# A change to a kernel

A Trainium2 kernel in Tile for eight cores. Each change is traced through the code before it is run; then its result is given, and at the end why.

## The inputs

From the reference program:

~~~python
D_MODEL = 1024
BATCH = 1
SEQ = 1024
DEPTH = 1
N_META = 16
CHUNK = 128
META_PAD = (-N_META) % CHUNK
RET_HEADS = 8
RET_DK = 64
RET_DV = 128
RET_QK_W = RET_HEADS * RET_DK
RET_V_W = RET_HEADS * RET_DV
MLA_HEADS = 8
MLA_Q_RANK = 384
MLA_KV_RANK = 256
MLA_NOPE = 64
MLA_ROPE = 32
MLA_DV = 64
MLA_QK = MLA_NOPE + MLA_ROPE
D_FF = ((-(-8 * D_MODEL // 3) + 255) // 256) * 256
ROPE_BASE = 10000.0
RMS_EPS = 1e-6
GN_EPS = 1e-5
SPLIT_SIZES = (RET_QK_W, RET_QK_W, RET_V_W, RET_V_W, MLA_Q_RANK, MLA_KV_RANK, MLA_ROPE, D_MODEL, D_MODEL)
SPLIT_IDX = tuple(int(s) for s in np.cumsum(SPLIT_SIZES)[:-1])
D_IN = int(sum(SPLIT_SIZES))
kernel_name = "hybrid_retention_mla_gated_encoder"
_drawn_inputs = setup_float32
def setup_float32(seed: int = 0) -> dict:
    key = jax.random.key(0)
    ks = jax.random.split(key, 24)
    f32 = jnp.float32
    def nrm(k, shape, fan_in):
        return jax.random.normal(k, shape, f32) * (fan_in ** -0.5)
    def gain(k, shape):
        return 1.0 + 0.02 * jax.random.normal(k, shape, f32)
    h_idx = jnp.arange(RET_HEADS, dtype=f32)
    gamma = 1.0 - 2.0 ** (-5.0 - h_idx)
    decay_base = jnp.log(-jnp.log(gamma))
    return {
        'x': jax.random.normal(ks[0], (BATCH, SEQ, D_MODEL), f32),
        'meta_tokens': jax.random.normal(ks[1], (N_META, D_MODEL), f32),
        'norm_mix_w': gain(ks[2], (DEPTH, D_MODEL)),
        'w_in': nrm(ks[3], (DEPTH, D_MODEL, D_IN), D_MODEL),
        'ret_decay_fwd': decay_base[None] + 0.05 * jax.random.normal(ks[4], (DEPTH, RET_HEADS), f32),
        'ret_decay_bwd': decay_base[None] + 0.05 * jax.random.normal(ks[5], (DEPTH, RET_HEADS), f32),
        'ret_gn_w': gain(ks[6], (DEPTH, RET_V_W)),
        'w_ret_out': nrm(ks[7], (DEPTH, RET_V_W, D_MODEL), RET_V_W),
        'mla_q_norm_w': gain(ks[8], (DEPTH, MLA_Q_RANK)),
        'w_uq': nrm(ks[9], (DEPTH, MLA_Q_RANK, MLA_HEADS * MLA_QK), MLA_Q_RANK),
        'mla_kv_norm_w': gain(ks[10], (DEPTH, MLA_KV_RANK)),
        'w_uk': nrm(ks[11], (DEPTH, MLA_KV_RANK, MLA_HEADS * MLA_NOPE), MLA_KV_RANK),
        'w_uv': nrm(ks[12], (DEPTH, MLA_KV_RANK, MLA_HEADS * MLA_DV), MLA_KV_RANK),
        'w_mla_out': nrm(ks[13], (DEPTH, MLA_HEADS * MLA_DV, D_MODEL), MLA_HEADS * MLA_DV),
        'w_o': nrm(ks[14], (DEPTH, D_MODEL, D_MODEL), D_MODEL),
        'norm_ffn_w': gain(ks[15], (DEPTH, D_MODEL)),
        'w_ffn_gate': nrm(ks[16], (DEPTH, D_MODEL, D_FF), D_MODEL),
        'w_ffn_up': nrm(ks[17], (DEPTH, D_MODEL, D_FF), D_MODEL),
        'w_ffn_down': nrm(ks[18], (DEPTH, D_FF, D_MODEL), D_FF),
        'norm_final_w': gain(ks[19], (D_MODEL,)),
    }
def setup_float32(seed=0):
    import zlib
    import numpy as np
    out = dict(_drawn_inputs(seed))
    spreads = {}
    factors = {'norm_mix_w': 3.718,
     'ret_gn_w': 7.971,
     'mla_q_norm_w': 8.0,
     'mla_kv_norm_w': 8.0,
     'norm_ffn_w': 12.805,
     'norm_final_w': 8.057}
    for name, (base, spread) in spreads.items():
        noise = np.random.default_rng([zlib.crc32(name.encode()), seed]).standard_normal(out[name].shape)
        drawn = base * np.exp(spread * noise) if base else spread * noise
        out[name] = __import__('jax').numpy.asarray(drawn.astype(out[name].dtype))
    for name, factor in factors.items():
        out[name] = (out[name] * factor).astype(out[name].dtype)
    return out
def setup_inputs():
    return {k: jnp.asarray(v).astype(jnp.bfloat16) for k, v in setup_float32(0).items()}
~~~

## The kernel

This version passes the check below.

~~~python
from contextlib import ExitStack
import numpy as np
import concourse.bass as bass
from concourse import mybir
F32, BF, FP16 = mybir.dt.float32, mybir.dt.bfloat16, mybir.dt.float16
AF, OP, AX = mybir.ActivationFunctionType, mybir.AluOpType, mybir.AxisListType
GROUP = [list(range(8))]
T, D, FF, NM = 1024, 1024, 2816, 16
SC = 96.0 ** -0.5
def input_shard_spec():
    m = ("core_a", "core_b", "hbm")
    return {
        "x": (None, m, None),
        "w_uq": (None, None, m),
        "w_uk": (None, None, m),
        "w_uv": (None, None, m),
        "ret_decay_fwd": (None, m),
        "ret_decay_bwd": (None, m),
        "ret_gn_w": (None, m),
    }
def rope_table(dim):
    half = dim // 2
    inv = (10000.0 ** (-np.arange(half, dtype=np.float32) / half)).astype(np.float32)
    ang = np.arange(T + NM, dtype=np.float32)[:, None] * inv[None, :]
    c, s = np.cos(ang), np.sin(ang)
    return np.stack([c, c], 1), np.stack([-s, s], 1)
def constants():
    rc, rs = rope_table(64)
    mc, ms = rope_table(32)
    ret = np.concatenate([rc[:, 0], rs.reshape(-1, 64)], 1)
    mla = np.concatenate([mc.reshape(-1, 32), ms.reshape(-1, 32)], 1)
    p = np.arange(128)
    pos, neg = np.maximum(p[None] - p[:, None], 0), np.maximum(p[:, None] - p[None], 0)
    cols = np.stack([127 - p, p, p + 1, 128 - p, np.maximum(15 - p, 0), 0 * p, 0 * p, 0 * p], 1)
    dec = np.concatenate([pos, neg, cols], 1).astype(np.float32)
    cs = (np.concatenate([mla[16:, 0:32].T, mla[16:, 32:64].T], 0) * SC).astype(np.float16)
    rot = ret[16:].reshape(8, 128, 96).transpose(1, 0, 2).reshape(128, 768).astype(np.float16)
    return ret[:16].astype(np.float16), mla.astype(np.float32), dec, cs, rot
def kernel(tc, ins, outs):
    nc = tc.nc
    E = mybir.EngineType
    with (
        tc.sbuf_pool(name="sb", bufs=1) as sb,
        tc.psum_pool(name="ps", bufs=1) as ps,
        tc.manual_schedule(engines={E.PE, E.Activation, E.DVE, E.Pool, E.SP}),
    ):
        body(tc, nc, sb, ps, ins, outs[0])
def body(tc, nc, sb, ps, ins, out):
    ret_np, mla_np, dec_np, cs_np, rot_np = constants()
    c_ret = nc.inline_tensor(ret_np, name="c_ret")
    c_mla = nc.inline_tensor(mla_np, name="c_mla")
    c_dec = nc.inline_tensor(dec_np, name="c_dec")
    c_cs = nc.inline_tensor(cs_np, name="c_cs")
    c_rot = nc.inline_tensor(rot_np, name="c_rot")
    c_id16 = nc.inline_tensor(np.eye(128, dtype=np.float16), name="c_id16")
    w_in = ins["w_in"][0].rearrange("(k p) n -> p k n", p=128)
    SYNC = mybir.DependencyInfo(mybir.DependencyClass.Sync, mybir.DependencyReason.DATA)
    flat = lambda ap: ap.rearrange("p t f -> p (t f)")
    v4 = lambda ap: ap.rearrange("p (b t) -> p b t", t=128)
    big = lambda name: ps.tile([128, 2, 512], F32, name=name, tag="big", bufs=2)
    mm = lambda name: ps.tile([128, 512], F32, name=name, tag="mm", bufs=4)
    tr = lambda name: ps.tile([128, 1024], FP16, name=name, tag="mm", bufs=4)
    half = lambda hf: slice(4 * hf, 4 * hf + 4)
    cols = lambda c: slice(512 * c, 512 * c + 512)
    opened, streams = [], []
    def exchange(shared, sems=1):
        if opened:
            opened.pop().__exit__(None, None, None)
        cm = tc.collective(replica_groups=GROUP, shared_outs=shared, sems=sems, stream=len(streams))
        streams.append(cm)
        cc = cm.__enter__()
        opened.append(cm)
        return cc
    bulk = []
    def load(dst, src):
        d = nc.sync.dma_start(out=dst, in_=src)
        if len(bulk) >= 3:
            tc.add_manual_dep(d.ins, bulk[-3].name, SYNC, reason="bounded prefetch")
        bulk.append(d.ins)
        return d
    def behind(d, trig):
        tc.add_manual_dep(d.ins, trig.ins.name, SYNC, reason="behind the exchange")
        return d
    def small(dst, src, eng):
        return eng.dma_start(out=dst, in_=src, allow_slow_non_contiguous=True)
    vec = lambda v, k: v[0].rearrange("(k p) -> p k", p=128)
    x_own = sb.tile([128, D], BF, name="x_own")
    nc.sync.dma_start(out=x_own[:], in_=ins["x"][0])
    id16 = sb.tile([128, 128], FP16, name="id16")
    nc.scalar.dma_start(out=id16[:], in_=c_id16[:, :])
    nw = sb.tile([128, 2, 8], BF, name="nw")
    small(nw[:, 0, :], vec(ins["norm_mix_w"], 8), nc.scalar)
    wh = sb.tile([128, 8, 384], BF, name="wh", tag="wh")
    wc = sb.tile([128, 8, 672], BF, name="wc", tag="W")
    for i in range(4):
        nc.sync.dma_start(out=wc[:, 2 * i:2 * i + 2, :], in_=w_in[:, 2 * i:2 * i + 2, 3072:3744])
    ucall = sb.tile([128, 8, D], FP16, name="ucall", tag="U")
    call = sb.tile([128, 8, 768], FP16, name="call", tag="C")
    oall = sb.tile([128, 8, 64], FP16, name="oall")
    yall = sb.tile([128, 8, 128], FP16, name="yall")
    cc0 = exchange([ucall[:], call[:], oall[:], yall[:]], sems=4)
    pid = nc.partition_id()
    x_meta = sb.tile([16, D], BF, name="x_meta", tag="sA")
    nc.gpsimd.dma_start(out=x_meta[:], in_=ins["meta_tokens"][:, :])
    mrot_own = sb.tile([128, 64], F32, name="mrot_own")
    small(mrot_own[:], c_mla[bass.ds(pid * 128 + 16, 128), :], nc.gpsimd)
    qkw = sb.tile([128, 6], BF, name="qkw")
    small(qkw[:, 0:3], vec(ins["mla_q_norm_w"], 3), nc.sync)
    small(qkw[:, 3:5], vec(ins["mla_kv_norm_w"], 2), nc.sync)
    small(qkw[:, 5:6], ins["ret_gn_w"][0].rearrange("(p o) -> p o", o=1), nc.sync)
    wuq = sb.tile([128, 3, 96], BF, name="wuq")
    small(wuq[:], ins["w_uq"][0].rearrange("(k p) n -> p k n", p=128), nc.sync)
    wukv = sb.tile([128, 2, 128], BF, name="wukv")
    small(wukv[:, :, 0:64], ins["w_uk"][0].rearrange("(k p) n -> p k n", p=128), nc.sync)
    small(wukv[:, :, 64:128], ins["w_uv"][0].rearrange("(k p) n -> p k n", p=128), nc.sync)
    for off, base, n in ((0, 0, 64), (64, 512, 64), (128, 1024, 128), (256, 2048, 128)):
        nc.sync.dma_start(out=wh[:, :, off:off + n], in_=w_in[:, :, bass.ds(pid * n + base, n)])
    mrotm = sb.tile([16, 64], F32, name="mrotm")
    nc.sync.dma_start(out=mrotm[:], in_=c_mla[0:16, :])
    qcs = sb.tile([128, T], FP16, name="qcs")
    nc.sync.dma_start(out=qcs[64:128, :], in_=c_cs[:, :])
    nhalf = sb.tile([128, 8], F32, name="nhalf")
    nc.vector.memset(nhalf[:], -0.5)
    ones = sb.tile([128, 128], FP16, name="ones")
    nc.vector.memset(ones[:], 1.0)
    cnat = sb.tile([128, 768], FP16, name="cnat")
    nc.vector.memset(cnat[:, 640:704], 0.0)
    nc.vector.memset(qcs[0:64, :], SC)
    av = sb.tile([128, 9, 65], FP16, name="av")
    nc.vector.memset(av[:, :, 64:65], 1.0)
    ak2 = sb.tile([97, T + NM], FP16, name="ak2")
    nc.vector.memset(ak2[96:97, :], 1.0)
    st = sb.tile([128, 8, 128], F32, name="st", tag="gd")
    nc.vector.memset(st[64:128, 0, :], 0.0)
    cmn = sb.tile([16, 384], FP16, name="cmn")
    nc.vector.memset(cmn[:, 256:320], 0.0)
    def rstd(dst, ms, eps, n=1, p=128):
        tmp = sb.tile([128, 8], F32, name="rtmp", bufs=4)
        nc.vector.tensor_scalar(tmp[:p, :n], ms, 1.0, eps, op0=OP.mult, op1=OP.add)
        return nc.gpsimd.tensor_tensor(dst, tmp[:p, :n], nhalf[:p, :n], op=OP.pow)
    junk = lambda: sb.tile([128, D], BF, name="junk", bufs=1)
    junkv = lambda: sb.tile([128, 512], BF, name="junkv", bufs=1)
    warm = lambda n: [nc.tensor.matmul(pw[:, 0:128], ones[:], ones[:], start=True, stop=True) for _ in range(n)]
    pw = mm("warm")
    warm(34)
    sso = sb.tile([128, 4], F32, name="sso")
    nc.scalar.activation(junk()[:, 0:512], x_own[:, 0:512], AF.Square, scale=1.0 / 32, accum_out=sso[:, 0:1])
    nc.vector.scalar_tensor_tensor(junkv()[:], x_own[:, 512:1024], 1.0 / D, x_own[:, 512:1024], op0=OP.mult, op1=OP.mult, accum_out=sso[:, 1:2])
    nwf = sb.tile([128, 2, 8], F32, name="nwf")
    r_own = sb.tile([128, 2], F32, name="r_own")
    rt = sb.tile([128, 1], F32, name="rt")
    nc.vector.scalar_tensor_tensor(rt[:], sso[:, 0:1], 1e-6, sso[:, 1:2], op0=OP.add, op1=OP.add)
    nc.gpsimd.tensor_tensor(r_own[:, 0:1], rt[:], nhalf[:, 0:1], op=OP.pow)
    nc.vector.tensor_copy(nwf[:, 0, :], nw[:, 0, :])
    dg = sb.tile([128, 128], FP16, name="dg", bufs=2)
    nc.vector.tensor_scalar(dg[:], id16[:], r_own[:, 0:1], None, op0=OP.mult)
    uT = sb.tile([128, 8, 128], FP16, name="uT")
    pto = [mm("pt_own0"), mm("pt_own1")]
    for k in range(8):
        nc.tensor.matmul(pto[k // 4][:, 128 * (k % 4):128 * (k % 4) + 128], x_own[:, 128 * k:128 * k + 128], dg[:], start=True, stop=True)
    nc.vector.tensor_tensor(uT[:, 4:8, :], v4(pto[1][:]), nwf[:, 0, 4:8].unsqueeze(2).to_broadcast((128, 4, 128)), op=OP.mult)
    for k in range(4):
        nc.scalar.activation(uT[:, k, :], pto[0][:, 128 * k:128 * k + 128], AF.Copy, scale=nwf[:, 0, k:k + 1])
    sel = sb.tile([128, 96], FP16, name="sel")
    nc.gpsimd.tensor_copy(sel[:], id16[:, 0:96])
    nc.gpsimd.tensor_copy(sel[96:128, 64:96], id16[96:128, 96:128])
    idn = sb.tile([128, 128], FP16, name="idn")
    nc.gpsimd.tensor_scalar(idn[:], id16[:], -1.0, None, op0=OP.mult)
    def rope(dst, src, cos, sin, shape, eng, dt=F32):
        p, n, h = shape
        a, b = (sb.tile([128, 4 if h == 32 else 1, 2, h], dt, name=f"rope_{i}{h}", bufs=3)[:p, :n] for i in "ab")
        eng.tensor_tensor(a, src, cos, op=OP.mult)
        for i in range(2):
            eng.tensor_tensor(b[:, :, i, :], src[:, :, 1 - i, :], sin[:, :, i, :], op=OP.mult)
        eng.tensor_tensor(dst, a, b, op=OP.add)
    h16 = lambda ap: ap.rearrange("p (n a h) -> p n a h", n=1, a=2)
    pcq, pck = mm("pcq"), mm("pck")
    for k in range(8):
        nc.tensor.matmul(pck[:, 0:288], uT[:, k, :], wc[:, k, 384:672], start=k == 0, stop=k == 7)
        nc.tensor.matmul(pcq[:, 0:384], uT[:, k, :], wc[:, k, 0:384], start=k == 0, stop=k == 7)
    ss = sb.tile([128, 4], F32, name="ss_c")
    rc = sb.tile([128, 4], F32, name="r_c")
    nc.scalar.activation(junk()[:, 0:256], pck[:, 0:256], AF.Square, scale=1.0 / 16, accum_out=ss[:, 1:2])
    nc.scalar.activation(junk()[:, 0:384], pcq[:, 0:384], AF.Square, scale=384.0 ** -0.5, accum_out=ss[:, 0:1])
    rope(h16(cnat[:, 704:736]), h16(pck[:, 256:288]), h16(mrot_own[:, 0:32]), h16(mrot_own[:, 32:64]), (128, 1, 16), nc.vector)
    pow_c = rstd(rc[:, 0:2], ss[:, 0:2], 1e-6, n=2)
    nc.vector.tensor_copy(cnat[:, 736:768], cnat[:, 704:736])
    qkwf = sb.tile([128, 6], F32, name="qkwf")
    nc.vector.tensor_copy(qkwf[:], qkw[:])
    nc.vector.tensor_scalar(cnat[:, 384:640], pck[:, 0:256], rc[:, 1:2], None, op0=OP.mult)
    nc.scalar.activation(cnat[:, 0:384], pcq[:, 0:384], AF.Copy, scale=rc[:, 0:1])
    wuqs = sb.tile([128, 3, 128], FP16, name="wuqs")
    wukvs = sb.tile([128, 2, 128], FP16, name="wukvs")
    nc.scalar.activation(junk()[0:16, :], x_meta[:], AF.Square, scale=1.0 / 32, accum_out=sso[0:16, 3:4])
    rstd(r_own[0:16, 1:2], sso[0:16, 3:4], 1e-6, p=16)
    pack = sb.tile([128, 768], FP16, name="pack")
    ptk, ptq = tr("pt_ck"), tr("pt_cq")
    for j in (3, 4, 5, 0, 1, 2):
        pt = ptq if j < 3 else ptk
        nc.tensor.transpose(pt[:, 128 * (j % 3):128 * (j % 3) + 128], cnat[:, 128 * j:128 * j + 128], id16[:])
    nc.vector.tensor_copy(pack[:, 384:768], ptk[:, 0:384])
    nc.vector.tensor_copy(pack[:, 0:384], ptq[:, 0:384])
    inc = cc0.remote_dma_broadcast_einops(call[:], pack[:], remote_sem=cc0.sems[0], repeat="R p f -> S p R f")
    inc0 = cc0.remote_dma_broadcast_einops(ucall[:], flat(uT[:]), remote_sem=cc0.sems[1], repeat="R p f -> S p R f")
    cc0.wait_inc(cc0.sems[0], inc, acquire=[call[:]], expected_ns=5500)
    cc0.wait_inc(cc0.sems[1], inc0, acquire=[ucall[:]], expected_ns=11000)
    for k in range(3):
        d = nc.gpsimd.tensor_scalar(wuqs[:, k, 0:96], wuq[:, k, :], qkwf[:, k:k + 1], None, op0=OP.mult)
        first_w = first_w if k else d
    nc.gpsimd.tensor_copy(wuqs[:, :, 96:112], wuqs[:, :, 80:96])
    nc.gpsimd.tensor_copy(wuqs[:, :, 112:128], wuqs[:, :, 64:80])
    for k in range(2):
        nc.gpsimd.tensor_scalar(wukvs[:, k, :], wukv[:, k, :], qkwf[:, 3 + k:4 + k], None, op0=OP.mult)
    crotm = sb.tile([16, 96], FP16, name="crotm")
    behind(nc.sync.dma_start(out=crotm[:], in_=c_ret[:, :]), first_w)
    dcy = sb.tile([128, 2], BF, name="dcy")
    for i, key in enumerate(("ret_decay_fwd", "ret_decay_bwd")):
        small(dcy[:, i:i + 1], ins[key][0:1, 0:1].to_broadcast((128, 1)), nc.sync)
    crot = sb.tile([128, 8, 96], FP16, name="crot")
    nc.sync.dma_start(out=crot[:], in_=c_rot.rearrange("p (t f) -> p t f", t=8) if hasattr(c_rot, "rearrange") else c_rot[:, :].rearrange("p (t f) -> p t f", t=8))
    cdec = sb.tile([128, 264], F32, name="cdec")
    nc.sync.dma_start(out=cdec[:], in_=c_dec[:, :])
    def ring(name, k, n, src, at=None):
        at = sb.tile([128, 4096], BF, name=name, tag="ring", bufs=9) if at is None else at
        r = at[:, :k * n].rearrange("p (k n) -> p k n", k=k)
        for h in range(2):
            load(r[:, h * k // 2:(h + 1) * k // 2], src[:, h * k // 2:(h + 1) * k // 2])
        return r
    wg = [ring(f"wg{i}", 8, 512, w_in[:, :, 3744 + 512 * i:4256 + 512 * i]) for i in range(4)]
    wro, wmo, wo = ([ring(f"{key}{i}", 4, D, ins[key][0].rearrange("(k p) n -> p k n", p=128)[:, 4 * i:4 * i + 4, :]) for i in range(n)]
                    for key, n in (("w_ret_out", 2), ("w_mla_out", 1), ("w_o", 2)))
    wf_bc = sb.tile([128, D], BF, name="wf_bc")
    load(wf_bc[:], ins["norm_final_w"].rearrange("(o d) -> o d", o=1).to_broadcast((128, D)))
    small(nw[:, 1, :], vec(ins["norm_ffn_w"], 8), nc.sync)
    FCH = [(512 * i, min(512, FF - 512 * i)) for i in range(6)]
    w_gate = ins["w_ffn_gate"][0].rearrange("(k p) n -> p k n", p=128)
    w_up = ins["w_ffn_up"][0].rearrange("(k p) n -> p k n", p=128)
    w_down = ins["w_ffn_down"][0].rearrange("(k p) n -> p k n", p=128)
    dgm = sb.tile([16, 16], FP16, name="dgm")
    nc.vector.tensor_scalar(dgm[:], id16[0:16, 0:16], r_own[0:16, 1:2], None, op0=OP.mult)
    uTm = sb.tile([128, 8, 16], FP16, name="uTm")
    pt = mm("pt_meta")
    for k in range(8):
        nc.tensor.matmul(pt[:, 16 * k:16 * k + 16], x_meta[:, 128 * k:128 * k + 128], dgm[:], start=True, stop=True)
    nc.vector.tensor_tensor(uTm[:], pt[:, 0:128].rearrange("p (k t) -> p k t", k=8), nwf[:, 0, :].unsqueeze(2).to_broadcast((128, 8, 16)), op=OP.mult)
    pcm = mm("pcm")
    for k in range(8):
        nc.tensor.matmul(pcm[0:16, 0:288], uTm[:, k, :], wc[:, k, 384:672], start=k == 0, stop=k == 7)
    prj = sb.tile([128, 9, 384], FP16, name="prj", tag="P")
    def meta_ret():
        pmm = mm("pmm")
        for k in range(8):
            nc.tensor.matmul(pmm[0:16, 0:256], uTm[:, k, :], wh[:, k, 0:256], start=k == 0, stop=k == 7)
        nc.scalar.copy(prj[0:16, 8, 0:256], pmm[0:16, 0:256])
    nc.scalar.activation(junk()[0:16, 0:256], pcm[0:16, 0:256], AF.Square, scale=1.0 / 16, accum_out=ss[0:16, 2:3])
    rstd(rc[0:16, 2:3], ss[0:16, 2:3], 1e-6, p=16)
    xTo = sb.tile([128, 2, 512], BF, name="xTo")
    def x_transposed():
        for a in range(2):
            ptx = mm("ptx")
            for b in range(4):
                k = 4 * a + b
                nc.tensor.matmul(ptx[:, 128 * b:128 * b + 128], x_own[:, 128 * k:128 * k + 128], id16[:], start=True, stop=True)
            nc.scalar.copy(xTo[:, a, :], ptx[:])
    x_transposed()
    warm(14)
    id32 = sb.tile([128, 128], F32, name="id32")
    nc.gpsimd.tensor_copy(id32[:], id16[:])
    gnh = sb.tile([128, 1], F32, name="gnh")
    nc.gpsimd.tensor_scalar(gnh[:], qkwf[:, 5:6], 0.5, None, op0=OP.mult)
    cmeta = sb.tile([128, 3, 16], FP16, name="cmeta")
    rgt = sb.tile([128, 8, 128], FP16, name="rgt", tag="rgt")
    sg = sb.tile([128, 8, 128], FP16, name="sg", tag="sg")
    qkr = sb.tile([128, 9, 128], FP16, name="qkr")
    qfb = sb.tile([128, 8, 128], FP16, name="qfb", tag="qfb")
    kfb = sb.tile([128, 9, 128], FP16, name="kfb", tag="kfb")
    ed = sb.tile([128, 3], F32, name="ed")
    dm = sb.tile([128, 128], F32, name="dm")
    mask = sb.tile([128, 128], F32, name="mask")
    wv = sb.tile([128, 8], F32, name="wv")
    wks = sb.tile([128, 8], F32, name="wks")
    r4 = lambda ap: ap.rearrange("p t (b h) -> p t b h", b=2)
    def rot(p, t0, n, c, tab, eng):
        ts, cs = slice(t0, t0 + n), slice(c, c + 64)
        rope(r4(qkr[:p, ts, cs]), r4(prj[:p, ts, cs]), tab[:, :, 0:32].unsqueeze(2).to_broadcast((p, n, 2, 32)), r4(tab[:, :, 32:96]), (p, n, 32), eng, FP16)
    def ret_proj(t):
        pm = mm("pm")
        for k in range(8):
            nc.tensor.matmul(pm[:, 0:384], ucall[:, t, 128 * k:128 * k + 128], wh[:, k, :], start=k == 0, stop=k == 7)
        nc.scalar.copy(prj[:, t, :], pm[:, 0:384])
    def decays_a():
        nc.scalar.activation(ed[:, 0:2], dcy[:], AF.Exp)
        nc.gpsimd.tensor_copy(ed[0:64, 2:3], ed[0:64, 0:1])
        nc.gpsimd.tensor_copy(ed[64:128, 2:3], ed[64:128, 1:2])
        for c, e in ((0, 0), (1, 1), (2, 0), (3, 1), (4, 0)):
            nc.gpsimd.tensor_scalar(wv[:, c:c + 1], cdec[:, 256 + c:257 + c], ed[:, e:e + 1], None, op0=OP.mult)
        nc.gpsimd.tensor_scalar(wv[:, 5:6], ed[:, 2:3], 128.0, None, op0=OP.mult)
        nc.vector.tensor_scalar(dm[:], cdec[:, 0:128], ed[:, 0:1], None, op0=OP.mult)
        nc.vector.scalar_tensor_tensor(dm[:], cdec[:, 128:256], ed[:, 1:2], dm[:], op0=OP.mult, op1=OP.add)
    def decays_b():
        nc.scalar.activation(wv[:, 0:6], wv[:, 0:6], AF.Exp, scale=-1.0)
        nc.scalar.activation(mask[:], dm[:], AF.Exp, scale=-1.0)
        nc.gpsimd.tensor_scalar(wks[:, 0:5], wv[:, 0:5], 0.125, None, op0=OP.mult)
        rot(16, 8, 1, 64, crotm[:].unsqueeze(1), nc.gpsimd)
        nc.gpsimd.tensor_scalar(kfb[0:16, 8, 0:64], qkr[0:16, 8, 64:128], wks[0:16, 4:5], None, op0=OP.mult)
    def ret_rot(hf):
        hs = half(hf)
        rot(128, 4 * hf, 4, 64, crot[:, hs], nc.vector)
        for i in range(2):
            nc.vector.tensor_scalar(kfb[:, hs, 64 * i:64 * i + 64], qkr[:, hs, 64:128], wks[:, i:i + 1], None, op0=OP.mult)
        rot(128, 4 * hf, 4, 0, crot[:, hs], nc.gpsimd)
        nc.scalar.activation(rgt[:, hs, :], prj[:, hs, 256:384], AF.Tanh, scale=0.5)
    def ret_q(hf):
        hs = half(hf)
        for i in range(2):
            nc.vector.tensor_scalar(qfb[:, hs, 64 * i:64 * i + 64], qkr[:, hs, 0:64], wv[:, 2 + i:3 + i], None, op0=OP.mult)
        nc.vector.scalar_tensor_tensor(sg[:, hs, :], rgt[:, hs, :], 1.0, prj[:, hs, 256:384], op0=OP.add, op1=OP.mult)
    keys = call[:, :, 640:768]
    aq = sb.tile([128, T], FP16, name="aq")
    aq2 = sb.tile([97, T], FP16, name="aq2")
    mx = sb.tile([128, 8], F32, name="mx")
    mxm = sb.tile([128, 8], F32, name="mxm")
    nm = sb.tile([128, 8], FP16, name="nm")
    on = sb.tile([128, 8, 64], FP16, name="on")
    pTT = []
    rs_o = sb.tile([128, 8], F32, name="rs_o")
    def meta_c():
        nc.vector.tensor_scalar(cmn[:, 0:256], pcm[0:16, 0:256], rc[0:16, 2:3], None, op0=OP.mult)
        rope(h16(cmn[:, 320:352]), h16(pcm[0:16, 256:288]), h16(mrotm[:, 0:32]), h16(mrotm[:, 32:64]), (16, 1, 16), nc.vector)
        nc.vector.tensor_copy(cmn[:, 352:384], cmn[:, 320:352])
    def meta_t():
        pt = tr("pt_cm")
        for j in range(3):
            nc.tensor.transpose(pt[:, 16 * j:16 * j + 16], cmn[:, 128 * j:128 * j + 128], id16[0:16, 0:16])
        nc.vector.tensor_copy(flat(cmeta[:]), pt[:, 0:48])
    def mla_q(hf):
        pq = mm("pq")
        for k in range(3):
            nc.tensor.matmul(pq[:], wuqs[:, k, :], call[:, half(hf), 128 * k:128 * k + 128], start=k == 0, stop=k == 2)
        nc.vector.tensor_tensor(aq[:, cols(hf)], pq[:], qcs[:, cols(hf)], op=OP.mult)
    def mla_k(hf):
        pk = mm("pk")
        for k in range(2):
            nc.tensor.matmul(pk[0:64, :], wukvs[:, k, 0:64], call[:, half(hf), 384 + 128 * k:512 + 128 * k], start=k == 0, stop=k == 1)
        (nc.vector.tensor_copy if hf else nc.scalar.copy)(keys[0:64, half(hf), :], v4(pk[0:64, :]))
    def mla_km():
        pk = mm("pk")
        for k in range(2):
            nc.tensor.matmul(pk[0:64, 0:16], wukvs[:, k, 0:64], cmeta[:, k, :], start=k == 0, stop=k == 1)
        nc.scalar.copy(cmeta[0:64, 2, :], pk[0:64, 0:16])
        pv = mm("pvm")
        for k in range(2):
            nc.tensor.matmul(pv[0:16, 0:64], cmeta[:, k, :], wukvs[:, k, 64:128], start=k == 0, stop=k == 1)
        nc.scalar.copy(av[0:16, 8, 0:64], pv[0:16, 0:64])
    def mla_mm():
        psm = mm("psm")
        for t in range(8):
            nc.tensor.matmul(psm[:, 16 * t:16 * t + 16], aq[:, 128 * t:128 * t + 128], cmeta[:, 2, :], start=True, stop=True)
        nc.vector.reduce_max(out=mxm[:], in_=psm[:, 0:128].rearrange("p (t m) -> p t m", t=8), axis=AX.X)
    def mla_ak2():
        nc.gpsimd.tensor_copy(ak2[0:96, 0:T].rearrange("p (t f) -> p t f", t=8), keys[0:96])
        nc.gpsimd.tensor_copy(ak2[0:96, T:T + NM], cmeta[0:96, 2, :])
    def mla_max(t):
        pS = big("pS")
        for j in range(2):
            nc.tensor.matmul(pS[:, j, :], aq[:, 128 * t:128 * t + 128], keys[:, 4 * j:4 * j + 4, :], start=True, stop=True)
        nc.vector.reduce_max(out=mx[:, t:t + 1], in_=pS[:], axis=AX.XY)
        if t % 4 == 3:
            nc.vector.tensor_tensor(nm[:, half(t // 4)], mx[:, half(t // 4)], mxm[:, half(t // 4)], op=OP.max)
    def mla_sel(hf):
        p2 = mm("p2")
        nc.tensor.matmul(p2[0:96, :], sel[:], aq[:, cols(hf)], start=True, stop=True)
        nc.scalar.copy(aq2[0:96, cols(hf)], p2[0:96, :])
    def mla_row(hf):
        pr = mm("pr")
        for i in range(4):
            t = 4 * hf + i
            nc.tensor.matmul(pr[96:97, 128 * i:128 * i + 128], nm[:, t:t + 1], idn[:], start=True, stop=True)
        nc.vector.tensor_copy(aq2[96:97, cols(hf)], pr[96:97, :])
    def mla_exp(hf, j):
        if j == 0:
            pTT.append(sb.tile([128, 9, 512], FP16, name=f"pT{hf}", tag="W"))
        pS = big("pST")
        for a in range(2):
            kt = 2 * j + a
            nc.tensor.matmul(pS[:, a, :], ak2[0:97, 128 * kt:128 * kt + 128], aq2[:, cols(hf)], start=True, stop=True)
        nc.scalar.activation(pTT[hf][:, 2 * j:2 * j + 2, :], pS[:], AF.Exp)
    def mla_expm(hf):
        pS = mm("pSm")
        nc.tensor.matmul(pS[0:16, :], ak2[0:97, T:T + NM], aq2[:, cols(hf)], start=True, stop=True)
        nc.scalar.activation(pTT[hf][0:16, 8, :], pS[0:16, :], AF.Exp)
    def mla_v():
        pv = mm("pv")
        pvv = pv[:].rearrange("p (t f) -> p t f", t=8)
        for t in range(8):
            for k in range(2):
                nc.tensor.matmul(pvv[:, t, :], call[:, t, 384 + 128 * k:512 + 128 * k], wukvs[:, k, 64:128], start=k == 0, stop=k == 1)
        nc.scalar.copy(av[:, 0:8, 0:64], pvv)
    def mla_pv(hf):
        hs = half(hf)
        po = mm("po")
        pov = po[:, 0:260].rearrange("p (t f) -> p t f", t=4)
        for i in range(4):
            for kt in (8, 0, 1, 2, 3, 4, 5, 6, 7):
                kp = 128 if kt < 8 else 16
                nc.tensor.matmul(pov[:, i, :], pTT[hf][:kp, kt, 128 * i:128 * i + 128], av[:kp, kt, :], start=kt == 8, stop=kt == 7)
        nc.vector.reciprocal(rs_o[:, hs], pov[:, :, 64])
        nc.vector.tensor_tensor(on[:, hs, :], pov[:, :, 0:64], rs_o[:, hs].unsqueeze(2).to_broadcast((128, 4, 64)), op=OP.mult)
    def mla_send():
        inc = cc0.remote_dma_broadcast_einops(oall[:], on[:], remote_sem=cc0.sems[2], rearrange="R p S f -> S p R f")
        cc0.wait_inc(cc0.sems[2], inc, acquire=[oall[:]], expected_ns=2500)
    stb = sb.tile([128, 8, 128], BF, name="stb", tag="sA")
    qT = sb.tile([64, 8, 128], FP16, name="rqT", tag="rqT")
    kT = sb.tile([64, 8, 128], FP16, name="rkT", tag="rkT")
    qfbT = sb.tile([128, 8, 128], FP16, name="qfbT", tag="rqfbT")
    vb = prj[:, :, 128:256]
    smk = sb.tile([128, 8, 128], BF, name="smk")
    yT = sb.tile([128, 8, 128], FP16, name="yT", tag="rkT")
    ygn = sb.tile([128, 8, 128], FP16, name="ygn", tag="rgt")
    yg = sb.tile([128, 8, 128], FP16, name="yg", tag="qfb")
    mv = sb.tile([128, 8, 2], F32, name="mv")
    rs_y = sb.tile([128, 8], F32, name="rs_y")
    nb = sb.tile([128, 8], F32, name="nb")
    pys = [None, None]
    def ret_tr(i):
        src, dst, w = ((qkr[:, 0:8, 0:64], qT, 64), (qkr[:, 0:8, 64:128], kT, 64), (qfb, qfbT, 128))[i]
        pt = tr("pt_r")
        for t in range(8):
            nc.tensor.transpose(pt[0:w, 128 * t:128 * t + 128], src[:, t, :], id16[:])
        if i == 0:
            nc.scalar.activation(flat(dst[:]), pt[0:w, :], AF.Copy, scale=0.125)
        else:
            nc.vector.tensor_copy(flat(dst[:]), pt[0:w, :])
    def ret_state():
        for a in range(2):
            pst = mm("pst")
            pv_ = v4(pst[:])
            for s in range(4 * a, 4 * a + 4):
                if s == 0:
                    nc.tensor.matmul(pv_[0:64, 0, :], kfb[0:16, 8, 0:64], prj[0:16, 8, 128:256], start=True, stop=True)
                    continue
                nc.tensor.matmul(pv_[0:64, s % 4, :], kfb[:, s - 1, 0:64], prj[:, s - 1, 128:256], start=True, stop=True)
                nc.tensor.matmul(pv_[64:128, s % 4, :], kfb[:, 8 - s, 64:128], prj[:, 8 - s, 128:256], start=True, stop=True)
            for s in range(4 * a, 4 * a + 4):
                if s == 0:
                    nc.vector.tensor_copy(st[0:64, 0, :], pv_[0:64, 0, :])
                else:
                    nc.vector.scalar_tensor_tensor(st[:, s, :], st[:, s - 1, :], wv[:, 5:6], pv_[:, s % 4, :], op0=OP.mult, op1=OP.add)
        nc.gpsimd.tensor_copy(stb[0:64], st[0:64])
        nc.scalar.copy(stb[64:128], st[64:128, ::-1, :])
    def ret_score(hf):
        psS = mm("psS")
        for i in range(4):
            t = 4 * hf + i
            nc.tensor.matmul(psS[:, 128 * i:128 * i + 128], kT[:, t, :], qT[:, t, :], start=True, stop=True)
        nc.vector.tensor_tensor(smk[:, half(hf), :], v4(psS[:]), mask[:].unsqueeze(1).to_broadcast((128, 4, 128)), op=OP.mult)
    def ret_y(hf):
        py = pys[hf] = mm("py")
        for i in range(4):
            t = 4 * hf + i
            o = py[:, 128 * i:128 * i + 128]
            nc.tensor.matmul(o, smk[:, t, :], vb[:, t, :], start=True, stop=False)
            nc.tensor.matmul(o, qfbT[:, t, :], stb[:, t, :], start=False, stop=True)
        st6 = sb.tile([128, 4, 6], F32, name="st6", bufs=2)
        for i in range(4):
            t = 4 * hf + i
            nc.vector.bn_stats(st6[:, i, :], py[:, 128 * i:128 * i + 128])
        for i in range(4):
            nc.vector.bn_aggr(mv[:, 4 * hf + i, :], st6[:, i, :])
        rstd(rs_y[:, half(hf)], mv[:, half(hf), 1], 1e-5, n=4)
    def ret_norm(hf):
        hs = half(hf)
        if hf:
            for i in range(4):
                t = 4 * hf + i
                nc.vector.tensor_scalar(ygn[:, t, :], pys[hf][:, 128 * i:128 * i + 128], mv[:, t, 0:1], rs_y[:, t:t + 1], op0=OP.subtract, op1=OP.mult)
            return
        nc.vector.scalar_tensor_tensor(nb[:, hs], mv[:, hs, 0], -1.0, rs_y[:, hs], op0=OP.mult, op1=OP.mult)
        for i in range(4):
            t = 4 * hf + i
            nc.scalar.activation(ygn[:, t, :], pys[hf][:, 128 * i:128 * i + 128], AF.Identity, scale=rs_y[:, t:t + 1], bias=nb[:, t:t + 1])
    def ret_gate(hf):
        hs = half(hf)
        nc.vector.tensor_tensor(yg[:, hs, :], ygn[:, hs, :], sg[:, hs, :], op=OP.mult)
    def ret_send():
        pt = tr("pt_y")
        for t in range(8):
            nc.tensor.transpose(pt[:, 128 * t:128 * t + 128], yg[:, t, :], id16[:])
        nc.vector.tensor_scalar(flat(yT[:]), pt[:], gnh[:], None, op0=OP.mult)
        inc = cc0.remote_dma_broadcast_einops(yall[:], yT[:], remote_sem=cc0.sems[3], rearrange="R p S f -> S p R f")
        cc0.wait_inc(cc0.sems[3], inc, acquire=[yall[:]], expected_ns=2500)
    gt = sb.tile([128, 4, 512], FP16, name="gt")
    pgs = [None] * 4
    def gates(c, part=None):
        if part in (None, 0):
            pgs[c] = mm("pg")
        for b in range(4) if part is None else (2 * part, 2 * part + 1):
            for k in range(8):
                nc.tensor.matmul(pgs[c][:, 128 * b:128 * b + 128], wg[c][:, k, 128 * b:128 * b + 128], uT[:, k, :], start=k == 0, stop=k == 7)
        if part in (None, 1):
            nc.scalar.activation(gt[:, c, :], pgs[c][:], AF.Tanh, scale=0.5)
    def proj(dst, w, src, nk, b0, n):
        for k in range(nk):
            for b in range(n):
                cs = slice(128 * (b0 + b), 128 * (b0 + b) + 128)
                nc.tensor.matmul(dst[:, 128 * b:128 * b + 128], w[k // 4][:, k % 4, cs], src[:, k, :], start=k + b == 0, stop=k + b == nk + n - 2)
    mla_q(0)
    mla_k(0)
    mla_k(1)
    meta_c()
    mla_q(1)
    mla_max(0)
    meta_t()
    mla_max(1)
    mla_v()
    mla_km()
    mla_max(2)
    mla_mm()
    mla_sel(0)
    mla_sel(1)
    mla_max(3)
    mla_ak2()
    ret_proj(0)
    mla_row(0)
    mla_max(4)
    ret_proj(1)
    mla_max(5)
    meta_ret()
    decays_a()
    decays_b()
    ret_proj(2)
    mla_max(6)
    ret_proj(3)
    mla_max(7)
    ret_proj(4)
    ret_rot(0)
    ret_q(0)
    mla_row(1)
    ret_proj(5)
    mla_exp(0, 0)
    ret_proj(6)
    mla_exp(0, 1)
    ret_proj(7)
    spare = sb.tile([128, 2, 4096], BF, name="spareU", tag="U")
    spare = [spare[:, 0, :], spare[:, 1, :], sb.tile([128, 4096], BF, name="spareC", tag="C")[:]]
    wgu, wdn = [], []
    for c, (o, n) in enumerate(FCH):
        wgu.append([ring(f"w{a}{c}", 8, n, w[:, :, o:o + n], spare.pop(0) if spare else None) for a, w in (("gate", w_gate), ("up", w_up))])
    for c in range(6):
        k = min(4, 22 - 4 * c)
        wdn.append(ring(f"wdown{c}", k, D, w_down[:, 4 * c:4 * c + k, :]))
    mla_exp(0, 2)
    ret_rot(1)
    mla_exp(0, 3)
    mla_expm(0)
    ret_tr(1)
    gates(0, 0)
    gates(0, 1)
    ret_state()
    ret_q(1)
    mla_pv(0)
    ret_tr(0)
    ret_tr(2)
    mla_exp(1, 0)
    ret_score(0)
    ret_score(1)
    mla_exp(1, 1)
    ret_y(0)
    ret_y(1)
    mla_exp(1, 2)
    mla_exp(1, 3)
    ret_norm(0)
    gates(1)
    mla_expm(1)
    ret_norm(1)
    ret_gate(0)
    ret_gate(1)
    ret_send()
    mla_pv(1)
    mla_send()
    gates(2)
    gates(3)
    oT = sb.tile([128, 4, 128], FP16, name="oT")
    mb = sb.tile([128, 8, 128], F32, name="mb", tag="gd")
    mT = sb.tile([128, 8, 128], BF, name="mT", tag="rqT")
    gtv = lambda i, b0, n: v4(flat(gt[:, 2 * i:2 * i + 2, :]))[:, b0:b0 + n, :]
    for b0, n in ((0, 4), (4, 4)):
        pyr = mm("pyr")
        proj(pyr, wro, yall, 8, b0, n)
        nc.vector.scalar_tensor_tensor(mb[:, b0:b0 + n, :], gtv(0, b0, n), 1.0, v4(pyr[:, 0:128 * n]), op0=OP.add, op1=OP.mult)
    nc.vector.tensor_copy(nwf[:, 1, :], nw[:, 1, :])
    pt = tr("pt_o")
    for k in range(4):
        nc.tensor.transpose(pt[:, 128 * k:128 * k + 128], flat(oall[:, 2 * k:2 * k + 2, :]), id16[:])
    nc.scalar.copy(flat(oT[:]), pt[:, 0:512])
    for b0, n in ((0, 4), (4, 3), (7, 1)):
        pym = mm("pym")
        proj(pym, wmo, oT, 4, b0, n)
        ma = sb.tile([128, 4, 128], F32, name="ma", tag="g1", bufs=2)[:, 0:n, :]
        nc.vector.scalar_tensor_tensor(ma, gtv(1, b0, n), 1.0, v4(pym[:, 0:128 * n]), op0=OP.add, op1=OP.mult)
        nc.vector.tensor_tensor(mT[:, b0:b0 + n, :], ma, mb[:, b0:b0 + n, :], op=OP.add)
    h2T = sb.tile([128, 8, 128], F32, name="h2T", tag="P")
    u2T = sb.tile([128, 8, 128], BF, name="u2T", tag="sA")
    sqT = sb.tile([128, 8, 128], BF, name="sqT", tag="sg")
    xTv = v4(flat(xTo[:]))
    for b0, n in ((0, 4), (4, 3), (7, 1)):
        ph = mm("ph")
        proj(ph, wo, mT, 8, b0, n)
        bs = slice(b0, b0 + n)
        nc.vector.scalar_tensor_tensor(h2T[:, bs, :], v4(ph[:, 0:128 * n]), 0.5, xTv[:, bs, :], op0=OP.mult, op1=OP.add)
        nc.vector.tensor_tensor(u2T[:, bs, :], h2T[:, bs, :], nwf[:, 1, bs].unsqueeze(2).to_broadcast((128, n, 128)), op=OP.mult)
        nc.scalar.activation(sqT[:, bs, :], h2T[:, bs, :], AF.Square)
    sq = sb.tile([128, 6], F32, name="sq")
    r2 = sb.tile([128, 2], F32, name="r2")
    r2b = sb.tile([128, 128], FP16, name="r2b")
    aT = sb.tile([128, 22, 128], BF, name="aT", tag="W")
    def ffn_half(c, a):
        n = FCH[c][1]
        pg = mm("pgu")
        for k in range(8):
            for b in range(n // 128):
                nc.tensor.matmul(pg[:, 128 * b:128 * b + 128], wgu[c][a][:, k, 128 * b:128 * b + 128], u2T[:, k, :], start=k + b == 0, stop=k + b == 6 + n // 128)
        return pg
    def factor_a():
        pss = big("pss")[:, 0, :]
        for b in range(8):
            nc.tensor.matmul(pss[:, 0:1], sqT[:, b, :], ones[:, 0:1], start=b == 0, stop=b == 7)
        nc.vector.tensor_scalar(sq[:, 5:6], pss[:, 0:1], 1.0 / D, None, op0=OP.mult)
        rstd(r2[:, 0:1], sq[:, 5:6], 1e-6)
        dg2 = sb.tile([128, 128], FP16, name="dg", bufs=2)
        nc.vector.tensor_scalar(dg2[:], id16[:], r2[:, 0:1], None, op0=OP.mult)
        return dg2
    def factor_b(dg2):
        prb = big("prb")[:, 0, :]
        nc.tensor.matmul(prb[:, 0:128], ones[:], dg2[:], start=True, stop=True)
        nc.vector.tensor_copy(r2b[:], prb[:, 0:128])
    h2 = sb.tile([128, D], F32, name="h2", tag="wh")
    def h2_natural():
        ptn = big("ptn")
        for b in range(8):
            nc.tensor.transpose(ptn[:, b // 4, 128 * (b % 4):128 * (b % 4) + 128], h2T[:, b, :], id32[:])
        nc.scalar.copy(h2[:].rearrange("p (a f) -> p a f", a=2), ptn[:])
    for c, (o, n) in enumerate(FCH):
        nb_ = n // 128
        pg = ffn_half(c, 0)
        if c == 0:
            dg2 = factor_a()
            h2_natural()
        pu = ffn_half(c, 1)
        if c == 0:
            factor_b(dg2)
            yfin = sb.tile([128, 8, D], BF, name="yfin", tag="U")
            rall = sb.tile([128, 8, 1], F32, name="rall")
            cc4 = exchange([yfin[:], rall[:]], sems=5)
        rb = r2b[:].unsqueeze(1).to_broadcast((128, nb_, 128))
        g1 = sb.tile([128, 512], F32, name="g1", bufs=2)
        nc.vector.tensor_tensor(v4(g1[:, 0:n]), v4(pg[:, 0:n]), rb, op=OP.mult)
        sl = sb.tile([128, 512], BF, name="sl", bufs=2)
        nc.scalar.activation(sl[:, 0:n], g1[:, 0:n], AF.Silu)
        sr = sb.tile([128, 512], BF, name="sr", bufs=2)
        nc.vector.tensor_tensor(v4(sr[:, 0:n]), v4(sl[:, 0:n]), rb, op=OP.mult)
        nc.vector.tensor_tensor(flat(aT[:, 4 * c:4 * c + nb_, :]), pu[:, 0:n], sr[:, 0:n], op=OP.mult)
    yo = sb.tile([128, D], BF, name="yo", tag="rqfbT")
    h3 = sb.tile([128, D], F32, name="h3", tag="gd")
    KQ = 8
    pd = [big("pd"), big("pd")]
    PIECES = ((0, 384, pd[0][:, 0, 0:384]), (384, 256, pd[1][:, 0, 0:256]), (640, 256, pd[0][:, 1, 0:256]), (896, 128, pd[1][:, 1, 0:128]))
    for k in range(KQ):
        for o, n, pq in PIECES:
            nc.tensor.matmul(pq, aT[:, k, :], wdn[k // 4][:, k % 4, o:o + n], start=k == 0, stop=False)
    for q, (o, n, pq) in enumerate(PIECES):
        cs = slice(o, o + n)
        for k in range(KQ, 22):
            nc.tensor.matmul(pq, aT[:, k, :], wdn[k // 4][:, k % 4, cs], start=False, stop=k == 21)
        nc.vector.tensor_tensor(h3[:, cs], pq, h2[:, cs], op=OP.add)
        nc.vector.tensor_tensor(yo[:, cs], h3[:, cs], wf_bc[:, cs], op=OP.mult)
        nc.scalar.activation(junk()[:, 0:n], h3[:, cs], AF.Square, scale=1.0 / 32, accum_out=sq[:, q:q + 1])
        if q == 2:
            nc.vector.reduce_sum(out=sq[:, 4:5], in_=sq[:, 0:3], axis=AX.X)
        inc = cc4.remote_dma_broadcast_einops(yfin[:, :, cs], yo[:, cs], remote_sem=cc4.sems[q], repeat="R p f -> S p R f")
    nc.vector.scalar_tensor_tensor(sq[:, 5:6], sq[:, 3:4], 1e-6, sq[:, 4:5], op0=OP.add, op1=OP.add)
    nc.gpsimd.tensor_tensor(r2[:, 1:2], sq[:, 5:6], nhalf[:, 0:1], op=OP.pow)
    inc2 = cc4.remote_dma_broadcast_einops(rall[:], r2[:, 1:2], remote_sem=cc4.sems[4], repeat="R p f -> S p R f")
    for q, (o, n, pq) in enumerate(PIECES):
        cc4.wait_inc(cc4.sems[q], inc, acquire=[yfin[:, :, o:o + n]], expected_ns=3000)
    cc4.wait_inc(cc4.sems[4], inc2, acquire=[rall[:]], expected_ns=2000)
    opened.pop().__exit__(None, None, None)
    out_t = out[0].rearrange("(r p) d -> p r d", p=128)
    for r in (0, 1, 2, 4, 5, 3, 6, 7):
        if r in (3, 6):
            nc.scalar.activation(yfin[:, r, :], yfin[:, r, :], AF.Copy, scale=rall[:, r, 0:1])
        else:
            nc.vector.tensor_scalar(yfin[:, r, :], yfin[:, r, :], rall[:, r, 0:1], None, op0=OP.mult)
    for lo, hi in ((0, 1), (1, 3), (3, 6), (6, 8)):
        nc.sync.dma_start(out=out_t[:, lo:hi, :], in_=yfin[:, lo:hi, :])
~~~

## The check

Each version is built for the chip and then run in the instruction-level simulator with its race detector on. The run must end, and the outputs must be finite and agree with the reference within bounds. A version can fail by a data race, a semaphore race, a deadlock, NaN or inf, wrong values, a read of memory that it has not written, or a refusal by the build. The simulator fills memory that was never written with NaN and refuses most reads of bytes that still belong to an earlier tile. Tile gives a tile its slot at its first write; tiles of one tag take their slots in the order in which the code first writes them, while other ready work may be reordered; a deadlock over slots is found when the kernel is built.

## Change 1, to the kernel above

~~~diff
--- before.py
+++ after.py
@@ -204,13 +204,14 @@
     inc0 = cc0.remote_dma_broadcast_einops(ucall[:], flat(uT[:]), remote_sem=cc0.sems[1], repeat="R p f -> S p R f")
     cc0.wait_inc(cc0.sems[0], inc, acquire=[call[:]], expected_ns=5500)
     cc0.wait_inc(cc0.sems[1], inc0, acquire=[ucall[:]], expected_ns=11000)
+    id32 = sb.tile([128, 128], F32, name="id32")
+    first_w = nc.gpsimd.tensor_copy(id32[:], id16[:])
     for k in range(3):
-        d = nc.gpsimd.tensor_scalar(wuqs[:, k, 0:96], wuq[:, k, :], qkwf[:, k:k + 1], None, op0=OP.mult)
-        first_w = first_w if k else d
-    nc.gpsimd.tensor_copy(wuqs[:, :, 96:112], wuqs[:, :, 80:96])
-    nc.gpsimd.tensor_copy(wuqs[:, :, 112:128], wuqs[:, :, 64:80])
+        nc.vector.tensor_scalar(wuqs[:, k, 0:96], wuq[:, k, :], qkwf[:, k:k + 1], None, op0=OP.mult)
+    nc.vector.tensor_copy(wuqs[:, :, 96:112], wuqs[:, :, 80:96])
+    nc.vector.tensor_copy(wuqs[:, :, 112:128], wuqs[:, :, 64:80])
     for k in range(2):
-        nc.gpsimd.tensor_scalar(wukvs[:, k, :], wukv[:, k, :], qkwf[:, 3 + k:4 + k], None, op0=OP.mult)
+        nc.vector.tensor_scalar(wukvs[:, k, :], wukv[:, k, :], qkwf[:, 3 + k:4 + k], None, op0=OP.mult)
     crotm = sb.tile([16, 96], FP16, name="crotm")
     behind(nc.sync.dma_start(out=crotm[:], in_=c_ret[:, :]), first_w)
     dcy = sb.tile([128, 2], BF, name="dcy")
@@ -252,8 +253,6 @@
         for k in range(8):
             nc.tensor.matmul(pmm[0:16, 0:256], uTm[:, k, :], wh[:, k, 0:256], start=k == 0, stop=k == 7)
         nc.scalar.copy(prj[0:16, 8, 0:256], pmm[0:16, 0:256])
-    nc.scalar.activation(junk()[0:16, 0:256], pcm[0:16, 0:256], AF.Square, scale=1.0 / 16, accum_out=ss[0:16, 2:3])
-    rstd(rc[0:16, 2:3], ss[0:16, 2:3], 1e-6, p=16)
     xTo = sb.tile([128, 2, 512], BF, name="xTo")
     def x_transposed():
         for a in range(2):
@@ -262,10 +261,8 @@
                 k = 4 * a + b
                 nc.tensor.matmul(ptx[:, 128 * b:128 * b + 128], x_own[:, 128 * k:128 * k + 128], id16[:], start=True, stop=True)
             nc.scalar.copy(xTo[:, a, :], ptx[:])
-    x_transposed()
-    warm(14)
-    id32 = sb.tile([128, 128], F32, name="id32")
-    nc.gpsimd.tensor_copy(id32[:], id16[:])
+    nc.scalar.activation(junk()[0:16, 0:256], pcm[0:16, 0:256], AF.Square, scale=1.0 / 16, accum_out=ss[0:16, 2:3])
+    rstd(rc[0:16, 2:3], ss[0:16, 2:3], 1e-6, p=16)
     gnh = sb.tile([128, 1], F32, name="gnh")
     nc.gpsimd.tensor_scalar(gnh[:], qkwf[:, 5:6], 0.5, None, op0=OP.mult)
     cmeta = sb.tile([128, 3, 16], FP16, name="cmeta")
@@ -314,6 +311,8 @@
         hs = half(hf)
         for i in range(2):
             nc.vector.tensor_scalar(qfb[:, hs, 64 * i:64 * i + 64], qkr[:, hs, 0:64], wv[:, 2 + i:3 + i], None, op0=OP.mult)
+    def ret_sg(hf):
+        hs = half(hf)
         nc.vector.scalar_tensor_tensor(sg[:, hs, :], rgt[:, hs, :], 1.0, prj[:, hs, 256:384], op0=OP.add, op1=OP.mult)
     keys = call[:, :, 640:768]
     aq = sb.tile([128, T], FP16, name="aq")
@@ -504,10 +503,13 @@
             for b in range(n):
                 cs = slice(128 * (b0 + b), 128 * (b0 + b) + 128)
                 nc.tensor.matmul(dst[:, 128 * b:128 * b + 128], w[k // 4][:, k % 4, cs], src[:, k, :], start=k + b == 0, stop=k + b == nk + n - 2)
+    meta_c()
+    meta_ret()
+    x_transposed()
+    warm(4)
     mla_q(0)
     mla_k(0)
     mla_k(1)
-    meta_c()
     mla_q(1)
     mla_max(0)
     meta_t()
@@ -525,7 +527,6 @@
     mla_max(4)
     ret_proj(1)
     mla_max(5)
-    meta_ret()
     decays_a()
     decays_b()
     ret_proj(2)
@@ -555,15 +556,17 @@
     mla_expm(0)
     ret_tr(1)
     gates(0, 0)
+    ret_tr(0)
+    ret_q(1)
     gates(0, 1)
     ret_state()
-    ret_q(1)
     mla_pv(0)
-    ret_tr(0)
     ret_tr(2)
+    ret_score(0)
     mla_exp(1, 0)
-    ret_score(0)
     ret_score(1)
+    ret_sg(0)
+    ret_sg(1)
     mla_exp(1, 1)
     ret_y(0)
     ret_y(1)
@@ -575,10 +578,10 @@
     ret_norm(1)
     ret_gate(0)
     ret_gate(1)
+    gates(2)
     ret_send()
     mla_pv(1)
     mla_send()
-    gates(2)
     gates(3)
     oT = sb.tile([128, 4, 128], FP16, name="oT")
     mb = sb.tile([128, 8, 128], F32, name="mb", tag="gd")
@@ -587,13 +590,14 @@
     for b0, n in ((0, 4), (4, 4)):
         pyr = mm("pyr")
         proj(pyr, wro, yall, 8, b0, n)
+        if b0 == 0:
+            pt = tr("pt_o")
+            for k in range(4):
+                nc.tensor.transpose(pt[:, 128 * k:128 * k + 128], flat(oall[:, 2 * k:2 * k + 2, :]), id16[:])
+            nc.scalar.copy(flat(oT[:]), pt[:, 0:512])
         nc.vector.scalar_tensor_tensor(mb[:, b0:b0 + n, :], gtv(0, b0, n), 1.0, v4(pyr[:, 0:128 * n]), op0=OP.add, op1=OP.mult)
     nc.vector.tensor_copy(nwf[:, 1, :], nw[:, 1, :])
-    pt = tr("pt_o")
-    for k in range(4):
-        nc.tensor.transpose(pt[:, 128 * k:128 * k + 128], flat(oall[:, 2 * k:2 * k + 2, :]), id16[:])
-    nc.scalar.copy(flat(oT[:]), pt[:, 0:512])
-    for b0, n in ((0, 4), (4, 3), (7, 1)):
+    for b0, n in ((0, 2), (2, 3), (5, 3)):
         pym = mm("pym")
         proj(pym, wmo, oT, 4, b0, n)
         ma = sb.tile([128, 4, 128], F32, name="ma", tag="g1", bufs=2)[:, 0:n, :]
@@ -662,7 +666,7 @@
         nc.vector.tensor_tensor(flat(aT[:, 4 * c:4 * c + nb_, :]), pu[:, 0:n], sr[:, 0:n], op=OP.mult)
     yo = sb.tile([128, D], BF, name="yo", tag="rqfbT")
     h3 = sb.tile([128, D], F32, name="h3", tag="gd")
-    KQ = 8
+    KQ = 4
     pd = [big("pd"), big("pd")]
     PIECES = ((0, 384, pd[0][:, 0, 0:384]), (384, 256, pd[1][:, 0, 0:256]), (640, 256, pd[0][:, 1, 0:256]), (896, 128, pd[1][:, 1, 0:128]))
     for k in range(KQ):
@@ -686,10 +690,14 @@
     cc4.wait_inc(cc4.sems[4], inc2, acquire=[rall[:]], expected_ns=2000)
     opened.pop().__exit__(None, None, None)
     out_t = out[0].rearrange("(r p) d -> p r d", p=128)
-    for r in (0, 1, 2, 4, 5, 3, 6, 7):
+    nc.vector.tensor_scalar(yfin[:, 0, 0:512], yfin[:, 0, 0:512], rall[:, 0, 0:1], None, op0=OP.mult)
+    nc.vector.tensor_scalar(yfin[:, 0, 512:1024], yfin[:, 0, 512:1024], rall[:, 0, 0:1], None, op0=OP.mult)
+    for r in (1, 2, 4, 5, 3, 6, 7):
         if r in (3, 6):
             nc.scalar.activation(yfin[:, r, :], yfin[:, r, :], AF.Copy, scale=rall[:, r, 0:1])
         else:
             nc.vector.tensor_scalar(yfin[:, r, :], yfin[:, r, :], rall[:, r, 0:1], None, op0=OP.mult)
-    for lo, hi in ((0, 1), (1, 3), (3, 6), (6, 8)):
+    nc.sync.dma_start(out=out_t[:, 0, 0:512], in_=yfin[:, 0, 0:512])
+    nc.sync.dma_start(out=out_t[:, 0, 512:1024], in_=yfin[:, 0, 512:1024])
+    for lo, hi in ((1, 3), (3, 6), (6, 8)):
         nc.sync.dma_start(out=out_t[:, lo:hi, :], in_=yfin[:, lo:hi, :])
~~~

### Trace

1. Hunks in diff order.
 - Weight scaling: `wuqs` and `wukvs` writes move from gpsimd to vector. `id32` moves up, and its gpsimd copy becomes `first_w`.
 - `Square` of `pcm`, with its `rstd`, moves below the definition of `x_transposed`. The early `x_transposed()` and `warm(14)` calls go.
 - `ret_q` is split, and `ret_sg` takes the `sg` write.
 - The call list starts with `meta_c, meta_ret, x_transposed, warm(4)`. The old `meta_c` and `meta_ret` calls go.
 - `ret_tr(0)` and `ret_q(1)` rise above `gates(0, 1)`. `ret_score(0)` goes before `mla_exp(1, 0)`. `ret_sg(0)` and `ret_sg(1)` follow `ret_score(1)`.
 - `gates(2)` goes before `ret_send`.
 - `pt_o` goes inside the `pyr` loop. The `pym` chunks become (0,2),(2,3),(5,3).
 - `KQ` goes from 8 to 4.
 - Output row block 0 is scaled and stored in two halves.

2. Weight scaling. `nc.vector.tensor_scalar(wuqs[:, k, 0:96], wuq[:, k, :], qkwf[:, k:k + 1], ...)` reads a bf16 tile and an fp32 [128,1] scalar, and writes fp16 in SBUF. The Trainium skill states that VectorE computes in fp32 and converts operands on load, so the types are legal.
 `qkwf` is written on vector above, before the `cnat` scaling. `wuq` and `wukv` come from sync DMAs with no dependency on vector.
 The copies 80:96 to 96:112 and 64:80 to 112:128 do not overlap; their read after write on one engine is ordered by generated semaphores. Every column 0..127 is still written before `mla_q(0)`.

3. Does the new `first_w` lose an ordering? `behind(nc.sync.dma_start(out=crotm[:], ...), first_w)` needs a traced instruction, and `first_w = nc.gpsimd.tensor_copy(id32[:], id16[:])` is one, again on gpsimd and after the broadcasts in text. `id16` arrives by the scalar queue and does not wait for `crotm`, so there is no loop. Only prefetch timing hangs on this edge: `crotm`'s data dependencies are tracked separately. `id32` keeps its name and size, is fully written, and is first read in `h2_natural`.

4. Meta path, with "mm" having 4 slots. `pw` is written by `warm(34)` and again by `warm(4)`, so it holds one slot until then and three serve the rest. First writes after the exchange are `pt_ck, pt_cq, pt_meta, pcm, pmm, ptx, ptx`, then the `pw` rewrite.
 Can the second `ptx` wait for ever? With `pcm`, `pmm` and the first `ptx` occupying three slots, it needs one release.
 - `pcm` is released by ACT `Square` and by vector `meta_c`, through `rstd` on vector and gpsimd.
 - ACT order is `Square(pcm)`, copy `pmm`, copy `ptx`, copy `ptx`.
 - Vector order is `uTm`, `rstd`'s `tensor_scalar`, `meta_c`.
 None of these stands behind the second `ptx`. `pmm` needs `wh`, whose sync DMAs are issued before the bounded loads and depend on no matmul. No cycle forms.

5. Data of the moved meta calls. `meta_c` reads `rc[0:16, 2:3]`, written by the `rstd` that now stands above it, and writes `cmn`; the zero columns 256:320 were set at the start. `meta_t` still follows.
 `meta_ret` writes `prj[0:16, 8, 0:256]` as the first write of tag "P"; the later "P" tile is `h2T`, far below. `decays_b` reads that row after it.
 `xTo` is written before its use in the `ph` loop, and its inputs `x_own` and `id16` are old. All of these names are defined before the call list.

6. `ret_sg`. Does `rgt` or `prj` vanish first? `sg` reads `rgt`, whose tag passes to `ygn`. `ygn` is first written in `ret_norm(0)`, after `ret_sg(1)`. `prj` lasts until `h2T`. `sg` is read by `ret_gate(0)`, later than both halves. `hs` is set in each of the two functions. Tag "sg" goes next to `sqT`, after the gates. That closes it.

7. `ret_tr(0)` and `ret_q(1)` rising. `ret_tr(0)` reads `qkr[:, 0:8, 0:64]`; half 0 was written by `ret_rot(0)`, half 1 by gpsimd in `ret_rot(1)`, both above. `ret_q(1)` reads the same half on vector and `wv` from `decays_b`.
 Slots: `pt_r`, `pg` of gate 0, `pt_r`, then `pst` twice. `pg` stays open across the transposes in another bank, and its column groups run one after another, so no `first_mm` meets an unfinished group.
 ACT then does the `qT` copy before the gate's `Tanh`. The copy needs only the transposes, which precede `gates(0, 1)` on PE. `ret_state` still has `kfb` from `ret_rot(1)`. No cycle.

8. `ret_score(0)` before `mla_exp(1, 0)` reads `kT` and `qT` from `ret_tr(1)` and `ret_tr(0)`, and `mask` from `decays_b`; all are earlier. `pT1` of tag "W" still follows `mla_pv(0)`, the last reader of `pT0`.

9. `gates(2)` before `ret_send`. First writes run `psS, psS, py, py, pg(1), pSm, pg(2), pt_y, po, pg(3)`. The seventh of these needs a released slot. `py` of half 0 is released by ACT in `ret_norm(0)`, ahead of the `Tanh` of gate 1. `psS` was read by vector before `ret_y`. `py` of half 1 is released by vector in `ret_norm(1)`, whose inputs predate `gates(2)`. The order always drains. `wg[2]` is among the first nine "ring" tiles, so it waits for no release, and its readers merely finish earlier.

10. `pt_o` in the loop. PE runs `pyr` for blocks 0..3, the transposes of `oall`, then `pyr` for blocks 4..7. `oall` is acquired by the wait in `mla_send`, and both sends precede this in the text; neither depends on these matmuls. `oT` is allocated above and written once, at `b0 == 0`. The first `mb` write on vector reads only the first `pyr` and `gt`.
 Chunks 2+3+3 = 8 cover every block. In `proj`, `start=k + b == 0` clears the bank once and `stop` falls at 3+n-1, equal to nk+n-2 for nk=4. The Trainium skill says a non-first matmul overwrites where the bit is clear and adds where it is set, so columns 128b accumulate correctly. `ma` is sliced `0:n` with n at most 3 of 4.

11. `KQ = 4`. The first loop does k=0..3 with `wdn[0]`, the second k=4..21: 22 terms per piece, `start` at k=0 and `stop` at 21. Each piece has its own bank: `pd[0]` row 0, `pd[1]` row 0, `pd[0]` row 1, `pd[1]` row 1. Vector reading a finished piece therefore shares no bank with PE on the next. `wdn` slots are freed by the feed-forward matmuls above, not by this order.

12. Output. Row 0 is scaled over 0:512 and 512:1024, each once, and r = 1,2,4,5,3,6,7 covers the rest. Half 0 spans pieces 0:384 and 384:640; both are acquired by waits above, as is `rall`. The DMAs cover row 0 in two halves, then 1:3, 3:6, 6:8. Shapes are [128,512] on both sides.

13. Weighing. No step left an open fault. The riskiest new access is the second `ptx` taking an "mm" slot while `pw` is held. `Square(pcm)` and `meta_c()` standing before `x_transposed()` close it, since they free `pcm` without any later matmul. What remains is build behaviour that the printed lines do not expose. The forecast is that the version passes.

Verdict before the run: it passes the check (chance of passing: 89 in 100).

### Result

The version passed the check.

## Why change 1 passed

A near version deadlocked:

~~~text
concourse.bass_interp.DeadlockException: Deadlock detected!
Tile ygn_396 (needed by I-959, InstActivation from kernel.py::480) is waiting for a slot of tag 'rgt' of pool 'sb' (bufs=1); all of that tag's slots are held by rgt_373.
Tile pg_1008 (needed by I-1009, InstMatmult from kernel.py::498) is waiting for a slot of tag 'mm' of pool 'ps' (bufs=4); all of that tag's slots are held by pSm_997, pg_963, py_908, py_929.
Tile wup2_690 (needed by I-691, InstDMACopy from kernel.py::76) is waiting for a slot of tag 'ring' of pool 'sb' (bufs=9); all of that tag's slots are held by w_mla_out0_329, w_o0_332, w_o1_335, w_ret_out0_323, w_ret_out1_326, wg2_317, wg3_320, wgate2_687, wup1_684.
[cut]
~~~

From that version to this one:

~~~diff
--- before.py
+++ after.py
@@ -566,4 +566,6 @@
     mla_exp(1, 0)
     ret_score(1)
+    ret_sg(0)
+    ret_sg(1)
     mla_exp(1, 1)
     ret_y(0)
@@ -575,6 +577,4 @@
     mla_expm(1)
     ret_norm(1)
-    ret_sg(0)
-    ret_sg(1)
     ret_gate(0)
     ret_gate(1)
~~~

The change takes the `sg` write out of `ret_q` into `ret_sg`, and that write is the last read of `rgt`. Tag "rgt" has one slot (`bufs=1`), and `ygn` takes it next, first written in `ret_norm(0)` on ScalarE. The slot is freed only after both `ret_sg` calls have read `rgt`. Here `ret_sg(0)` and `ret_sg(1)` stand after `ret_score(1)`, ahead of `ret_norm(0)`, so the reads are queued first. Before the change `ret_q(0)` and `ret_q(1)` held them, also ahead.

In the near version the calls stood after `ret_norm(1)`. The message says `ygn_396`, needed by I-959, an InstActivation, waits for the slot held by `rgt_373`. Vector keeps the written order under `tc.manual_schedule`. `ret_norm(1)` also writes `ygn` on vector, ahead of `ret_sg`, so the reads that would free the slot stood behind writes waiting for it.

The other two waits are likely consequences: `py_908`, `pg_963` and `pSm_997` keep their "mm" slots because ScalarE is stuck, `py_929` keeps its slot because its last reader, `ret_norm(1)` on vector, is stuck too, and `wup2_690` waits on "ring" tiles still to be read. The deciding rule comes from the code and the message: a one-slot tag passes on only after its last reader, which must not be queued behind the next tile's writes.

On a chip. No chip run of this version is shown, and a pass in the simulator leaves that open.

The trace in hindsight. The forecast was right. Step 6 decided it: it asked whether `rgt` vanishes first and closed with "`ygn` is first written in `ret_norm(0)`, after `ret_sg(1)`", which is exactly the order that the near version reverses. No step's conclusion is false; only step 4's wording slips, since `pt_ck` and `pt_cq`, which head its list of first writes "after the exchange", are written before the sends, and its slot count does not turn on that. Step 13 named the second `ptx` as the riskiest access; that slot closes as stated, but the near version's message names tag "rgt", the subject of step 6. Step 9's claim that the "mm" order drains rests on `ret_norm(0)` getting the `ygn` slot, so it depends on step 6; the near version's message shows `pg_1008` waiting when that fails. The pass settles the doubts over slots and values in the simulator.

To carry over. When a read is split out of one function and called later under `tc.manual_schedule`, check whether its tile's one-slot tag passes to another tile, and that the moved read still stands ahead of every write to that tile on the reading engine.
